# A change to a kernel

A Trainium2 kernel in raw Bass. Each change is traced through the code before it is run; then its result is given, and at the end why.

## The inputs

From the reference program:

~~~python
D_MODEL = 1024
BATCH = 1
SEQ = 512
DEPTH = 2
HEAD_DIM = 64
ROPE_THETA = 10000.0
NORM_EPS = 1e-6
BLOCK = 128
A_HEADS = 6
IDX_HEADS = 8
IDX_DIM = 64
TOPK_MAX = 256
B_GROUPS = ((128, 1), (512, 4), (2048, 16))
B_HEADS_PER_GROUP = 4
B_HEADS = B_HEADS_PER_GROUP * len(B_GROUPS)
C_HEADS = 8
C_KV_HEADS = 2
C_WINDOW = 128
N_BRANCHES = 3
D_FF = 4 * D_MODEL
IN_WIDTHS = (A_HEADS * HEAD_DIM, HEAD_DIM, HEAD_DIM,
             IDX_HEADS * IDX_DIM, IDX_DIM, IDX_HEADS,
             B_HEADS * HEAD_DIM, B_HEADS * HEAD_DIM, B_HEADS * HEAD_DIM,
             C_HEADS * HEAD_DIM, C_KV_HEADS * HEAD_DIM, C_KV_HEADS * HEAD_DIM,
             N_BRANCHES * D_MODEL)
IN_WIDTH = sum(IN_WIDTHS)
SB_HEADS = 4
MLA_HEADS = 4
RWKV_HEADS = 8
SB_WIDTH = SB_HEADS * HEAD_DIM
MLA_WIDTH = MLA_HEADS * HEAD_DIM
RWKV_WIDTH = RWKV_HEADS * HEAD_DIM
MIX_WIDTH = SB_WIDTH + MLA_WIDTH + RWKV_WIDTH
MLA_Q_LORA = 192
MLA_KV_LORA = 128
MLA_NOPE_DIM = 64
MLA_ROPE_DIM = 32
def setup_inputs(seed=0):
    out = dict(first_inputs(seed))
    for name, value in second_inputs(seed + 1).items():
        if name != "x":
            out[name + "_2"] = value
    return out
def setup_inputs(seed=0):
    import zlib
    import numpy as np
    out = dict(_drawn_inputs(seed))
    spreads = {}
    factors = {'idx_k_norm': 3.262,
     'sinks': 8.0,
     'mla_q_norm_2': 8.0,
     'mla_kv_norm_2': 8.0,
     'rwkv_w2_2': 3.809,
     'rwkv_a0_2': 6.695,
     'rwkv_gn_g_2': 8.0,
     'rwkv_gn_b_2': 8.0,
     'ffn_conv_b_2': 8.0}
    for name, (base, spread) in spreads.items():
        noise = np.random.default_rng([zlib.crc32(name.encode()), seed]).standard_normal(out[name].shape)
        drawn = base * np.exp(spread * noise) if base else spread * noise
        out[name] = __import__('jax').numpy.asarray(drawn.astype(out[name].dtype))
    for name, factor in factors.items():
        out[name] = (out[name] * factor).astype(out[name].dtype)
    return out
~~~

## The kernel

This version passes the check below. Parts that the changes do not touch are left out, as marked.

~~~python
from contextlib import ExitStack
import numpy as np
import concourse.bass as bass
from concourse import mybir
F32 = mybir.dt.float32
F32R = mybir.dt.float32r
I32 = mybir.dt.int32
ALU = mybir.AluOpType
ACT = mybir.ActivationFunctionType
AX_X = mybir.AxisListType.X
P = 128
L = 512
D = 1024
DC = D // P
TB = L // P
DEPTH = 2
HD = 64
A_HEADS, IDX_HEADS, B_GROUP_HEADS, C_HEADS = 6, 8, 4, 8
# ... lines 19 to 21 left out
NEG = -1.0e30
TAKEN = -3.0e38
ALPHA = float((2 * DEPTH) ** 0.25)
T_IK, T_AQ, T_AK, T_IQ, T_BQ, T_BK, T_CQ, T_CK = 0, 1, 4, 5, 9, 15, 21, 25
N_QK = 27
# ... lines 27 to 40 left out
P1_ATTN, P1_MLP, P1_IK, P1_SINK, P1_FINAL, P1_NSINK = 0, 8, 16, 17, 25, 40
N_P1 = 33
C1_INV, C1_SIGN, C1_ID, C1_ONE, C1_BLK, C1_CAUSAL, C1_WIN, C1_DIL = 0, 1, 2, 130, 258, 386, 514, 770
C1_DIL16 = C1_DIL + 4 * L
# ... lines 45 to 47 left out
QW = NOPE + RD
# ... lines 49 to 70 left out
    def up(self, instruction, by=1):
        instruction.then_inc(self.sem, by)
        self.n += by
        return self.sem, self.base + self.n
class Banks:
    def __init__(self, start=0, count=8):
        self.fills, self.at, self.next, self.count = [start] * 8, {}, 0, count
    def plan(self, name):
        b = self.next
        self.next = (b + 1) % self.count
        self.fills[b] += 1
        self.at[name] = (b, self.fills[b], 0)
    def plan_body(self, names, times):
        at = []
        before = list(self.fills)
# ... lines 86 to 94 left out
def build(nc, d, debug=False, stop=None):
    ctx = ExitStack()
    with ctx:
# ... lines 98 to 102 left out
        def sb(name, shape, dt=F32):
# ... lines 104 to 109 left out
        cst = place("cst", 4096, 4800)
        prm = place("prm", 8896, 200)
        small = place("small", 9096, 64)
        ctx.enter_context(nc.sbuf_tensor("fence", [P, ROOM], F32))
        ps = ctx.enter_context(nc.psum_tensor("ps", [P, 8, L], F32))
# ... lines 115 to 124 left out
        for turn, names in enumerate((SHARED + EVEN, SHARED + ODD)):
            sems = []
            own = [sem(f"{n}_{turn}") for n in ("act_own", "dve_own", "loaded")]
            sets.append((sems, [sem(f"bank{b}_full_{turn}") for b in range(8)], [sem(f"bank{b}_read_{turn}") for b in range(8)],
                         [sem(f"raw{i}_landed_{turn}") for i in range(4)], {n: sem(f"{n}_{turn}") for n in names}, *own))
        stored = sem("stored")
        sems, full, read, landed, S, act_own, dve_own, loaded = sets[0]
        def close_block():
# ... lines 133 to 135 left out
            sems, full, read, landed, S, act_own, dve_own, loaded = sets[1 if sems is sets[0][0] else 0]
# ... lines 137 to 140 left out
        causal = cst[:, C1_CAUSAL:C1_CAUSAL + P]
        u_hi, u_lo = place("u_hi", 9160, DC, L, dt=F32R), place("u_lo", 13256, DC, L, dt=F32R)
        qk = place("qk", 34488, N_QK, L)
# ... lines 144 to 151 left out
        pt = place("pt", 31176, 2, 1536)
        score = place("score", 7176, 3, L)
# ... lines 154 to 167 left out
        def banks_counted(sy):
            for b in range(8):
                sy.sem_inc(read[b], 1)
                sy.sem_inc(full[b], 1)
        def come_ahead(sy):
            for j in range(2):
                sy.sem_inc(landed[j], 16)
        def bank_to_fill(pe, jobs, name, it=None):
            b, n, per = jobs.at[name]
            if per:
                pe.wait_ge(read[b], it * per + (n - 1))
            elif n > 1:
                pe.wait_ge(read[b], n - 1)
            return b
        def bank_filled(eng, jobs, name, it=None):
            b, n, per = jobs.at[name]
            eng.wait_ge(full[b], it * per + n if per else n)
            return b
        def read_of(jobs, name, it=None):
            b, n, per = jobs.at[name]
            return read[b], (it * per + n if per else n)
# ... lines 189 to 219 left out
        def token_inverse(dve, jobs, name, own, roots=1, eps=1e-6):
            b = bank_filled(dve, jobs, name)
            nc.vector.tensor_scalar(token_cols, ps[:, b, 0:2 * TB:2], 1.0 / D, eps, ALU.mult, ALU.add).then_inc(read[b], 1)
            dve.wait_ge(S["root"], roots)
            dve.wait_ge(*own.up(nc.vector.reciprocal(token_cols, token_cols)))
            nc.vector.tensor_copy(flat[:, :, :], token_cols.unsqueeze(2).to_broadcast([P, TB, P])).then_inc(S["spread"], 1)
        def token_turn(pe, last_read=None):
# ... lines 227 to 231 left out
            m.then_inc(S["turned"], 1)
# ... lines 233 to 257 left out
        def norm_apply(dve, gain, r, x, dst=None, lo=False):
# ... lines 259 to 278 left out
        def split_w_hi(act, W, k, count, width=2048):
            raw, hi, lo = W
            nc.scalar.activation(hi[:, k % 2, 0:width], raw[:, k % raw.shape[1], 0:width], ACT.Copy).then_inc(S["w_hi"], 1)
# ... lines 282 to 299 left out
        def dense_tile(pe, jobs, name, W, k, half, first_wait=None, it=None, x=None, first=0):
# ... lines 301 to 304 left out
            for c in range(DC):
                if first_wait is not None:
# ... lines 307 to 317 left out
        def w1_pieces(layer, i):
# ... lines 319 to 321 left out
            if k >= S1_V:
                first = i if i % 2 else i - 1
                to = WA_raw[:, i % 4, :].rearrange("p (k c) -> p k c", c=512)
                rows = slice((i - first) * DC // 2, (i - first + 1) * DC // 2)
# ... lines 326 to 334 left out
        def fetch_next(sy, layer):
            sy.dma_start(prm[:, 0:N_P1], d["prm1"][layer:layer + 1].rearrange("a p c -> p (a c)")).then_inc(S["ahead"], 16)
# ... lines 337 to 351 left out
        def fetch_next2(sy, layer, room):
            sy.wait_ge(S["kept_prm"], 1)
            sy.dma_start(prm[:, 0:N_P2], d["prm2"][layer:layer + 1].rearrange("a p c -> p (a c)")).then_inc(S["ahead"], 16)
# ... lines 355 to 373 left out
        jobs = Banks()
        jobs.plan("sum")
        with nc.Block() as block:
            @block.sync
            def _(sy):
                sy.dma_start(swp[:, 0, :].bitcast(I32), d["pos"]).then_inc(landed[0], 16)
                sy.dma_start(cst[:, 0:C1_ID], d["cst1"][:, 0:C1_ID]).then_inc(landed[0], 16)
                for c in range(DC):
                    sy.dma_start(h[:, c, :], d["x"][c]).then_inc(loaded, 16)
                sy.dma_start(cst[:, C1_ID:C1_CAUSAL], d["cst1"][:, C1_ID:C1_CAUSAL]).then_inc(landed[1], 16)
                fetch_next(sy, 0)
                sy.dma_start(cst[:, C1_CAUSAL:N_C1], d["cst1"][:, C1_CAUSAL:N_C1]).then_inc(landed[2], 16)
# ... lines 386 to 396 left out
            def _(dve, jobs=jobs):
# ... lines 398 to 407 left out
                for dst, quarter in ((sin, 0.0), (cos, 0.25)):
# ... lines 409 to 423 left out
                    nc.vector.tensor_scalar(dst, dst, -3.1415925, None, ALU.max).then_inc(S["rope_arg"], 1)
# ... lines 425 to 428 left out
                nc.vector.tensor_scalar(sin, sin, cst[:, C1_SIGN:C1_SIGN + 1], None, ALU.mult).then_inc(dve_own, 1)
            @block.scalar
            def _(act, jobs=jobs):
                def wave(n, dst):
                    act.wait_ge(S["rope_arg"], n + 1)
                    nc.scalar.activation(dst, dst, ACT.Sin).then_inc(S["rope_sin"], 1)
# ... lines 435 to 443 left out
        for layer in range(DEPTH):
# ... lines 445 to 489 left out
            with nc.Block() as block:
# ... lines 491 to 500 left out
                def _(pe, jobs=jobs):
# ... lines 502 to 513 left out
                    def values(i, s):
                        for kh in range(2):
                            slab_ready(pe, i + kh)
                            w_hi, w_lo = (w.rearrange("p (k c) -> p k c", c=512)[:, :, 0:V_WIDTH[s]]
                                          for w in (WA_hi[:, (i + kh) % 3, :], WA_lo[:, (i + kh) % 4, :]))
                            for tb in range(TB):
                                b = bank_to_fill(pe, jobs, ("v", s, tb)) if kh == 0 else jobs.at["v", s, tb][0]
                                tok = slice(tb, L, TB) if s == 1 else slice(tb * P, (tb + 1) * P)
                                for k in range(DC // 2):
                                    c = kh * DC // 2 + k
                                    m = product3(ps[:, b, 0:V_WIDTH[s]], u_hi[:, c, tok], u_lo[:, c, tok], w_hi[:, k, :], w_lo[:, k, :],
                                                 c == 0, c == DC - 1)
                                if kh == 1:
                                    m.then_inc(full[b], 1)
                                elif (s, tb) == (0, TB - 1):
                                    m.then_inc(S["v_half"], 1)
                                if (s, kh, tb) == (0, 0, 0):
                                    b = bank_to_fill(pe, jobs, "ik_sum")
                                    pe.wait_ge(S["ik_squared"], 1)
                                    nc.tensor.matmul(ps[:, b, :], blk, iksq, start=True, stop=True).then_inc(full[b], 1)
                    def index(b, hp):
                        if b == 1:
                            pe.wait_ge(S["roped"], 1 + TILES.index(T_IQ + hp))
                        for e in range(2):
                            bank = bank_to_fill(pe, jobs, ("index", b, 2 * hp + e))
                            r = slice(HD * e, HD * e + HD)
                            nc.tensor.matmul(ps[:, bank, 0:(b + 1) * P], qk[r, T_IQ + hp, b * P:(b + 1) * P],
                                             qk[r, T_IK, 0:(b + 1) * P], start=True, stop=True).then_inc(full[bank], 1)
# ... lines 542 to 555 left out
                def _(act, jobs=jobs):
                    act.sem_inc(S["w_hi"], AHEAD)
# ... lines 558 to 567 left out
                    def index(b, hp):
                        for e in range(2):
# ... lines 570 to 573 left out
                            nc.scalar.activation(rel[:, e, 0:(b + 1) * P], ps[:, bank, 0:(b + 1) * P], ACT.Relu,
                                                 scale=HD ** -0.5).then_inc(read[bank], 1)
                    for i, k in enumerate(SLABS):
                        if i in VPAIR:
# ... lines 578 to 583 left out
                            for tb in range(TB):
# ... lines 585 to 587 left out
                                else:
# ... lines 589 to 592 left out
                                    nc.scalar.activation(iw[:, tb, :], ps[:, b, at + 3 * HD:at + 3 * HD + IDX_HEADS], ACT.Copy,
                                                         scale=IDX_HEADS ** -0.5).then_inc(read[b], 1)
# ... lines 595 to 617 left out
                def _(dve, jobs=jobs):
# ... lines 619 to 624 left out
                    def rope(i, t, src, done):
                        dve.wait_ge(S["swapped"], 4 * (i + 1))
                        nc.vector.tensor_tensor(qk[:, t, :], src, cos, ALU.mult).then_inc(*done[:2])
                        dve.wait_ge(*own.up(nc.vector.tensor_tensor(halves[:, i % 2, :], halves[:, i % 2, :], sin, ALU.mult)))
                        dve.wait_ge(done[0], done[2])
                        if t in SHARED_TILE:
                            lower, upper = slice(0, HD), slice(HD, P)
                            for to, row, frm in ((SHARED_TILE[t], upper, upper), (SHARED_TILE[t], lower, upper), (t, upper, lower)):
                                dve.wait_ge(*own.up(nc.vector.tensor_tensor(qk[row, to, :], qk[frm, t, :], halves[frm, i % 2, :],
# ... lines 634 to 642 left out
                    def index(b, hp):
                        w = (b + 1) * P
                        for e in range(2):
# ... lines 646 to 651 left out
                            if hd == 0:
                                nc.vector.tensor_scalar(score[:, b - 1, 0:w], rel[:, e, 0:w], iw[:, b, hd:hd + 1], None,
                                                        ALU.mult).then_inc(S["iscored"], 1)
                            else:
                                dve.wait_ge(S["iscored"], i)
                                nc.vector.scalar_tensor_tensor(score[:, b - 1, 0:w], rel[:, e, 0:w], iw[:, b, hd:hd + 1],
                                                               score[:, b - 1, 0:w], ALU.mult, ALU.add).then_inc(S["iscored"], 1)
                        if hp == IDX_HEADS // 2 - 1:
                            dve.wait_ge(S["iscored"], IDX_HEADS * b)
                            dve.wait_ge(*own.up(nc.vector.tensor_tensor(score[:, b - 1, b * P:w], score[:, b - 1, b * P:w],
                                                                        causal, ALU.add)))
                    def topk():
                        for b in range(1, TB):
                            row = score[:, b - 1, 0:(b + 1) * P]
                            for _ in range(TOPK // 8):
                                yield b
                                dve.wait_ge(*own.up(nc.vector.max(out=small[:, 32:40], in_=row)))
                                dve.wait_ge(*own.up(nc.vector.match_replace(out=row, in_to_replace=small[:, 32:40],
                                                                            in_values=row, imm_value=TAKEN)))
                            dve.wait_ge(*own.up(nc.vector.tensor_scalar(row, row, TAKEN / 2, NEG, ALU.is_gt, ALU.mult)))
# ... lines 672 to 675 left out
                    nc.vector.tensor_scalar(rstd, ps[:, b, :], 1.0 / HD, 1e-6, ALU.mult, ALU.add).then_inc(read[b], 1)
                    dve.wait_ge(S["root"], 1)
                    dve.wait_ge(*own.up(nc.vector.reciprocal(rstd, rstd)))
                    nc.vector.scalar_tensor_tensor(ikn[0:HD], ikn[0:HD], prm[0:HD, P1_IK:P1_IK + 1], rstd[0:HD], ALU.mult, ALU.mult)\
# ... lines 680 to 683 left out
                    for n, t in enumerate(TILES):
                        if n < 2:
                            continue
# ... lines 687 to 689 left out
                        for _ in range(2 + n % 2):
                            if row is not None and n - 1 >= INDEX_AT[row * IDX_HEADS // 2 - 1]:
                                row = next(picks, None)
                    while row is not None:
                        row = next(picks, None)
            close_block()
            b_units = [("B", j, r) for r in range(TB) for j in range(B_GROUP_HEADS // 2)]
            c_units = [("C", j, b) for b in range(TB) for j in range(C_HEADS // 2)]
            a_units = [("A", j, b) for b in range(TB) for j in range(A_HEADS // 2)]
            units = []
            for i, unit in enumerate(b_units):
                units += [unit, *c_units[2 * i:2 * i + 2], *a_units[3 * i // 2:3 * (i + 1) // 2]]
            def unit_width(unit):
                br, hd, b = unit
                return 6 * P if br == "B" else min(b + 1, 2) * P if br == "C" else (b + 1) * P
            def steps():
                for k in range(len(units) + 5):
                    yield [k - lag if 0 <= k - lag < len(units) else None for lag in (0, 1, 3, 4, 5)]
            FIRST = 1024
            BY_DVE = [k for k, unit in enumerate(units) if unit[0] == "B" or k >= len(units) - 2]
            SHARED = [k for k in BY_DVE if units[k][0] == "B"]
            def heads_of_dve(k):
                return 0 if k not in BY_DVE else 1 if k in SHARED else 2
            def heads_of_pool(k):
                return 2 - heads_of_dve(k)
            def turned(k):
# ... lines 716 to 731 stand in the diff
            def half(hd):
                return slice(HD * (hd % 2), HD * (hd % 2) + HD)
            def exps(k):
                return sc[k % 4], unit_width(units[k])
            def per_unit(at, k):
                return small[:, at + 2 * (k % 4):at + 2 * (k % 4) + 2]
            MIN_AT, DEN_AT, INV_AT, SINK_AT, PART_AT = 0, 8, 16, 24, 32
            def turn_done(eng, jobs, k):
                bank, n, _ = jobs.at["pt", k, len(turned(k)) - 1]
                eng.wait_ge(full[bank], n)
            with nc.Block() as block:
                @block.sync
                def _(sy, jobs=jobs):
                    last_b = max(k for k, unit in enumerate(units) if unit[0] == "B")
                    for e in range(2):
                        bank, n, _ = jobs.at["logits", last_b, 1, e]
                        sy.wait_ge(full[bank], n)
                    fetch_ahead(sy, WC[0], d["w1"], S1_MERGE, SLOT)
                @block.tensor
                def _(pe, jobs=jobs):
                    def logits(k):
# ... lines 753 to 758 stand in the diff
                                if br == "A":
                                    nc.tensor.matmul(ps[:, bank, 0:w], qk[r, T_AQ + j, b * P:(b + 1) * P],
                                                     qk[r, T_AK, 0:w], start=True, stop=True).then_inc(full[bank], 1)
                                elif br == "C":
# ... lines 763 to 778 stand in the diff
                        for part, cs in enumerate(turned(k)):
                            last, mine = cs[-1] // n, heads_of_dve(k)
                            if mine:
                                pe.wait_ge(S["scaled_dve"], sum(map(heads_of_dve, range(k))) + min(last + 1, mine))
                            if last >= mine:
                                pe.wait_ge(S["scaled"], sum(map(heads_of_pool, range(k))) + last + 1 - mine)
                            bank = bank_to_fill(pe, jobs, ("pt", k, part))
                            for c in cs:
                                out, src = ps[:, bank, (c % 4) * P:(c % 4 + 1) * P], x[:, c // n, c % n * P:(c % n + 1) * P]
                                m = nc.tensor.transpose(out, src, ident)
                            m.then_inc(full[bank], 1)
                    def values(k):
                        br, j, b = units[k]
                        n = unit_width(units[k]) // P
                        for part in range(len(turned(k))):
                            pe.wait_ge(*read_of(jobs, ("pt", k, part)))
                        bank = bank_to_fill(pe, jobs, ("o", k))
                        for c in range(n):
                            for e in range(2):
                                hd = 2 * j + e
                                if br == "A":
                                    v = av[:, c, :]
                                elif br == "C":
                                    v = cv[:, b + 1 - n + c, hd // 4 * HD:(hd // 4 + 1) * HD]
                                elif c < 4:
                                    v = bv[:, c, hd * HD:(hd + 1) * HD]
                                else:
                                    v = bv[:, b, (4 * (c - 3) + hd) * HD:(4 * (c - 3) + hd + 1) * HD]
# ... lines 807 to 819 stand in the diff
                        b, m, _ = jobs.at["o", k - 2]
                        eng.wait_ge(full[b], m)
                    cs = turned(k)[part]
                    return bank, pt[:, k % 2, cs[0] * P:(cs[-1] + 1) * P], ps[:, bank, 0:len(cs) * P]
                def pt_by_dve(k):
                    return units[k][0] == "B"
                @block.scalar
                def _(act, jobs=jobs):
                    for s0, s1, s2, s3, s4 in steps():
                        if s1 is not None:
                            k = s1
                            x, w = exps(k)
                            act.wait_ge(S["row_min"], k + 1)
                            if units[k][0] == "C":
                                nc.scalar.activation(per_unit(SINK_AT, k), per_unit(SINK_AT, k), ACT.Exp)
                            for e in range(2):
                                nc.scalar.activation(x[:, e, 0:w], x[:, e, 0:w], ACT.Exp, bias=per_unit(MIN_AT, k)[:, e:e + 1],
                                                     scale=-1.0, accum_out=per_unit(DEN_AT, k)[:, e:e + 1]).then_inc(S["exped"], 1)
                        if s4 is not None:
                            k = s4
                            bank = bank_filled(act, jobs, ("o", k))
                            tile, cols = o_place(units[k])
                            nc.scalar.activation(o_hi[:, tile, cols], ps[:, bank, 0:P], ACT.Copy).then_inc(S["o_kept"], 1)
                        if s2 == len(units) - 4:
                            act.wait_ge(S["ahead"], 32)
                            nc.scalar.activation(WC[1][:, 0, 0:FIRST], WC[0][:, 0, 0:FIRST], ACT.Copy).then_inc(S["first_hi"], 1)
                        if s2 is not None and not pt_by_dve(s2):
                            for part in range(len(turned(s2))):
                                bank, dst, src = pt_copy(act, jobs, s2, part)
                                nc.scalar.activation(dst, src, ACT.Copy).then_inc(read[bank], 1)
                @block.gpsimd
                def _(pool, jobs=jobs):
                    for k in range(len(units)):
                        x, w = exps(k)
                        if not heads_of_pool(k):
                            continue
                        pool.wait_ge(S["den_ready"], k + 1)
                        for e in range(heads_of_dve(k), 2):
                            nc.gpsimd.tensor_scalar(x[:, e, 0:w], x[:, e, 0:w], per_unit(INV_AT, k)[:, e:e + 1], None, ALU.mult)\
                              .then_inc(S["scaled"], 1)
                @block.vector
                def _(dve, jobs=jobs):
# ... lines 862 to 904 stand in the diff
                            tile, cols = o_place(units[k])
                            dve.wait_ge(S["o_kept"], k + 1)
                            nc.vector.tensor_tensor(o_lo[:, tile, cols], ps[:, bank, 0:P], o_hi[:, tile, cols].bitcast(F32),
                                                    ALU.subtract).then_inc(read[bank], 1)
                        if s2 is not None and pt_by_dve(s2):
# ... lines 910 to 915 stand in the diff
                            dve.wait_ge(S["exped"], 2 * (k + 1))
                            if units[k][0] == "C":
                                dve.wait_ge(*own.up(nc.vector.tensor_tensor(den, den, per_unit(SINK_AT, k), ALU.add)))
                            nc.vector.reciprocal(per_unit(INV_AT, k), den).then_inc(S["den_ready"], 1)
                            if k in BY_DVE:
                                x, w = exps(k)
                                dve.wait_ge(S["den_ready"], k + 1)
                                for e in range(heads_of_dve(k)):
                                    nc.vector.tensor_scalar(x[:, e, 0:w], x[:, e, 0:w], per_unit(INV_AT, k)[:, e:e + 1], None, ALU.mult)\
                                      .then_inc(S["scaled_dve"], 1)
                            if k == len(units) - 1:
                                dve.wait_ge(S["first_hi"], 1)
                                nc.vector.tensor_tensor(WC[2][:, 0, 0:FIRST], WC[0][:, 0, 0:FIRST], WC[1][:, 0, 0:FIRST].bitcast(F32),
                                                        ALU.subtract)
            close_block()
            m_hi, m_lo = place("m_hi", 26568, DC, L, dt=F32R), place("m_lo", 30664, DC, L, dt=F32R)
            gate, gtmp = place("gate", 34760, 3, L), place("gtmp", 36296, 3, L)
            BR = {0: (0, 3), 1: (3, 2), 2: (5, 4)}
            jobs = Banks(start=1)
            jobs.plan_body([(w, q, j) for q in range(2) for w in ("gate", "branch") for j in range(3)], DC // 2)
            for n in range(DC):
                jobs.plan(("wo", n))
            jobs.plan("sum")
            N_C = N_MERGE + N_WO
# ... lines 940 to 942 left out
            with nc.Block() as block:
# ... lines 944 to 1032 left out
                def _(dve, jobs=jobs):
                    dve.sem_inc(S["gated"], 1)
                    dve.sem_inc(S["m_lo"], 1)
# ... lines 1036 to 1065 left out
                    for n in range(DC):
# ... lines 1067 to 1069 left out
                        dve.sem_inc(S["h_ready"], 1)
# ... lines 1071 to 1090 left out
            with nc.Block() as block:
                @block.sync
                def _(sy, jobs=jobs):
# ... lines 1094 to 1097 left out
                    sy.sem_inc(S["slab_used"], 1)
# ... lines 1099 to 1108 left out
                    else:
                        for c in (slice(0, C1_ID), slice(C2_CAUSAL, C2_SIN)):
                            sy.dma_start(cst[:, c], d["cst2"][:, c]).then_inc(loaded, 16)
                        for to, frm in ((slice(0, 96), slice(0, 96)), (slice(96, P), slice(64, 96))):
                            sy.dma_start(cst[to, C2_SIN:N_C2], d["cst2"][frm, C2_SIN:N_C2]).then_inc(loaded, 16)
# ... lines 1114 to 1126 left out
                            dense_tile(pe, jobs, ("up", t), WF, t // 2, t % 2, it=hf)
# ... lines 1128 to 1174 left out
                def _(act, jobs=jobs):
                    act.sem_inc(S["w_hi"], AHEAD)
# ... lines 1177 to 1204 left out
                def _(pool):
                    pool.sem_inc(S["w_lo"], AHEAD)
# ... lines 1207 to 1213 left out
                    if layer == DEPTH - 1:
# ... lines 1215 to 1220 left out
                        nc.gpsimd.tensor_copy(i4[HD:P, :, 0, :], i4[HD:P, :, 1, :]).then_inc(S["k_ready"], 1)
# ... lines 1222 to 1224 left out
                def _(dve, jobs=jobs):
                    dve.sem_inc(S["hid_sq"], 2)
# ... lines 1227 to 1232 left out
                    for hf in range(2):
                        for t in range(HF):
# ... lines 1235 to 1241 left out
                            dve.sem_inc(S["hid_sq"], 1)
# ... lines 1243 to 1245 left out
                        for n in range(DC):
                            b = bank_filled(dve, jobs, ("down", n), hf)
                            nc.vector.tensor_tensor(h[:, n, :], h[:, n, :], ps[:, b, :], ALU.add).then_inc(read[b], 1)
                            if hf == 1:
                                dve.wait_ge(*read_of(jobs, ("down", n), hf))
                                dve.sem_inc(S["h_ready"], 1)
# ... lines 1252 to 1274 left out
        before = place("before", 15304, PAIRS, L)[:, :, :]
# ... lines 1276 to 1286 left out
        for layer in range(DEPTH):
# ... lines 1288 to 1317 left out
            with nc.Block() as block:
# ... lines 1319 to 1394 left out
                def _(act, jobs=jobs):
# ... lines 1396 to 1402 left out
                    act.sem_inc(S["w_hi"], AHEAD)
                    for c in range(DC):
                        act.wait_ge(S["normed"], c + 1)
                        for dst, done in ((u_hi, "u_hi"), (h, "ln_out")):
                            nc.scalar.activation(dst[:, c, :], h[:, c, :], ACT.Identity,
                                                 bias=small[:, NORM_SHIFT + c:NORM_SHIFT + c + 1]).then_inc(S[done], 1)
                            act.wait_ge(S["u_hi"], c + 1)
                    act.wait_ge(S["prm_ready"], 1)
                    for n, t in enumerate(TILES):
                        b = bank_filled(act, jobs, ("t", t))
                        if t < T2_RW:
                            dst = [sbqk[:, 0, :], sbqk[:, 1, :], sbqk[:, 2, :], sbqk[:, 3, :], cq[:, 0, :], cq[:, 1, :],
                                   ckv][t]
                            nc.scalar.activation(dst, ps[:, b, :], ACT.Copy).then_inc(read[b], 1)
# ... lines 1417 to 1429 left out
                        for at, dst, src in ((T2_CQ, msq[:, 0, :], cq[:, 0, :]), (T2_CQ + 1, msq[0:64, 1, :], cq[0:64, 1, :]),
                                             (T2_CKV, msq[:, 2, :], ckv)):
                            if t == at:
                                act.wait_ge(*read_of(jobs, ("t", t)))
                                nc.scalar.activation(dst, src, ACT.Square).then_inc(S["mla_squared"], 1)
# ... lines 1435 to 1557 left out
            ROW_MIN, ROW_DEN, ROW_INV = 0, 8, 16
# ... lines 1559 to 1574 left out
            with nc.Block() as block:
                @block.tensor
                def _(pe, jobs=jobs):
                    for what, a in STEPS:
# ... lines 1579 to 1601 left out
                        if what == "O":
                            pe.wait_ge(S["sb_weight"], 2 * a + 2)
                            b = bank_to_fill(pe, jobs, ("O", a))
                            for c in range(TB):
                                for e in range(2):
                                    hd = 2 * a + e
                                    i = nc.tensor.matmul(ps[half(hd), b, c * P:L], sbv[:, c, hd * HD:(hd + 1) * HD],
                                                         zs[e][:, zcols(c)], start=(c == 0), stop=(c == TB - 1),
                                                         skip_group_check=True)
# ... lines 1611 to 1660 left out
                def _(act, jobs=jobs):
                    own = Signal(act_own)
                    for what, a in STEPS:
                        if what == "A":
# ... lines 1665 to 1670 left out
                            nc.scalar.activation(sp[a % 2], sp[a % 2], ACT.Exp, scale=-1.0).then_inc(S["sb_exp"], 1)
# ... lines 1672 to 1677 left out
                        if what == "Q":
                            t = QUARTER[a]
                            act.wait_ge(S["scanned"], PAIRS)
                            nc.scalar.activation(grow[a], since[:, :, t], ACT.Exp, scale=-DECAY).then_inc(S["first_exp"], 1)
                            nc.scalar.activation(before[:, :, t], before[:, :, t], ACT.Exp, scale=DECAY).then_inc(S["first_exp"], 1)
# ... lines 1683 to 1690 left out
                        if what == "K":
                            b = bank_filled(act, jobs, ("K", a))
                            nc.scalar.activation(mk[0:HD, 2 * a, :], ps[0:HD, b, :], ACT.Copy)
                            nc.scalar.activation(mk[0:HD, 2 * a + 1, :], ps[HD:P, b, :], ACT.Copy).then_inc(read[b], 1)
# ... lines 1695 to 1698 left out
                        if what == "E":
                            for e in range(2):
                                act.wait_ge(*read_of(jobs, ("G", a, e)))
                                nc.scalar.activation(logits_of(a, e), logits_of(a, e), ACT.Exp, bias=per_pair(ROW_MIN, a)[:, e:e + 1],
                                                     scale=-1.0, accum_out=per_pair(ROW_DEN, a)[:, e:e + 1]).then_inc(S["exped"], 1)
# ... lines 1704 to 1739 left out
                def _(dve, jobs=jobs):
# ... lines 1741 to 1743 left out
                    for what, a in STEPS:
                        if what == "Z":
# ... lines 1746 to 1748 left out
                            for e in range(2):
                                for g in ZGROUPS:
                                    b = bank_filled(dve, jobs, ("z", 2 * a + e, g))
                                    x = zs[e][:, zgroup(g)]
                                    nc.vector.tensor_scalar(x, ps[:, b, 0:x.shape[1]], HD ** -0.5, None, ALU.mult).then_inc(read[b], 1)
# ... lines 1754 to 1778 left out
                        if what == "G":
                            w = unit(a)[2]
                            for e in range(2):
# ... lines 1782 to 1785 left out
                                nc.vector.tensor_tensor_reduce(out=logits_of(a, e), in0=ps[:, b, 0:w],
                                                               in1=cst[:, C2_CAUSAL + L - w:C2_CAUSAL + L],
                                                               scale=-(QW ** -0.5), scalar=-NEG, op0=ALU.add, op1=ALU.min,
                                                               accum_out=per_pair(ROW_MIN, a)[:, e:e + 1]).then_inc(read[b], 1)
# ... lines 1790 to 1834 left out
            def mask(c):
# ... lines 1836 to 1849 left out
            AFTER = {"p2": ("ip2", ALU.add), "mt": ("q2", ALU.subtract), "m2": ("im2", ALU.add)}
# ... lines 1851 to 1931 left out
            def front_pe(pe, jobs, g, what):
                b = bank_to_fill(pe, jobs, (what, g))
                src = dict(a=alpha, b=beta, k=rk, r=rr, v=rv)
# ... lines 1935 to 1946 left out
            def front_dve(dve, jobs, g, what):
# ... lines 1948 to 1950 left out
                src = blocks(ps[:, b, :])
# ... lines 1952 to 2078 left out
            with nc.Block() as block:
# ... lines 2080 to 2085 left out
                def _(pe, jobs=jobs):
                    for what in FRONT:
                        front_pe(pe, jobs, 0, what)
                    for g in range(NR + 1):
                        for s in range(len(SOLVE)):
                            if g < NR:
                                for res, lhs, rhs, _ in SOLVE[s]:
# ... lines 2093 to 2095 left out
                                    for j in range(2 * PAIRS):
                                        at = slice(j * CH, (j + 1) * CH)
                                        for r in ROWS:
                                            m = nc.tensor.matmul(ps[r, b, at], T(lhs, g)[r, at], T(rhs, g)[r, at],
                                                                 start=(j == 0), stop=(j == 2 * PAIRS - 1),
                                                                 skip_group_check=True)
# ... lines 2102 to 2111 left out
                def _(act, jobs=jobs):
# ... lines 2113 to 2121 left out
                    for g in range(NR + 1):
                        for s in range(len(SOLVE)):
# ... lines 2124 to 2128 left out
                            if g > 0:
                                what, c = CHAIN[s], 2 * (g - 1) + s // 4
                                if what in "rx":
                                    b = bank_filled(act, jobs, (what, c))
                                    nc.scalar.activation(rbuf if what == "r" else xbuf, ps[:, b, 0:PAIRS * CH], ACT.Copy,
                                                         scale=-1.0 if what == "r" else 1.0).then_inc(read[b], 1)
# ... lines 2135 to 2160 left out
                def _(dve, jobs=jobs):
# ... lines 2162 to 2172 left out
                    for g in range(NR + 1):
                        for s in range(len(SOLVE)):
                            if g < NR:
                                for res, _, _, who in SOLVE[s]:
                                    if who != "act":
                                        b = bank_filled(dve, jobs, (res, g))
                                        dst = inv[g % 2] if res == "inv" else T(res, g)
# ... lines 2180 to 2184 left out
                                for res, *_ in SOLVE[s]:
                                    if res in AFTER:
                                        dst, op = AFTER[res]
# ... lines 2188 to 2322 left out
            with nc.Block() as block:
# ... lines 2324 to 2398 left out
                            dense_tile(pe, jobs, ("up", j), W2, j, 1, it=it)
# ... lines 2400 to 2403 left out
                        dense_tile(pe, jobs, ("up", f"t{j}"), W2, j, 1)
# ... lines 2405 to 2440 left out
                def _(act, jobs=jobs):
                    act.sem_inc(S["gelu"], 1)
                    for k in range(4):
                        act.wait_ge(landed[k], 16)
                        src = W2[0][:, k, :] if k < 2 else WO_raw[:, k, :]
# ... lines 2446 to 2456 left out
                    def pair(conv, up, k, it, j, landings, m=-1):
                        b = bank_filled(act, jobs, conv, it)
                        act.wait_ge(S["gelu"], k + 1)
                        nc.scalar.activation(cv2, ps[:, b, :], ACT.Identity, bias=col(P2_CB, k),
                                             scale=col(P2_CW + 2 * FF2, k)).then_inc(S["mixed"], 1)
# ... lines 2462 to 2525 left out
                def _(dve, jobs=jobs):
                    own = Signal(dve_own)
                    def wo_lo(k):
                        src = W2[0][:, k, :] if k < 2 else WO_raw[:, k, :]
# ... lines 2530 to 2637 left out
def _first_weights(w_in, w_a, w_b, w_c, w_o, w_up, w_down):
    o = W_OFF
    r = lambda name, n, at=0: list(range(o[name] + at, o[name] + at + n))
    qk = (r("ik", 64) * 2 + r("aq", 384) + r("ak", 64) * 2 + r("iq", 512) + r("bq", 768) + r("bk", 768) + r("cq", 512)
# ... lines 2642 to 2648 left out
        cut = lambda w, c0: w[:, c0 + n * P:c0 + (n + 1) * P].reshape(-1, P, P).transpose(1, 0, 2).reshape(P, -1)
# ... lines 2650 to 2653 left out
    for half in range(2):
# ... lines 2655 to 2660 left out
def _first_constants():
# ... lines 2662 to 2671 left out
    s2 = np.arange(2 * P)[None] - P
# ... lines 2673 to 2726 left out
def layout(x):
# ... lines 2728 to 2735 left out
    prm = np.zeros((DEPTH, P, N_P1), np.float32)
    for l in range(DEPTH):
        prm[l, :, P1_ATTN:P1_ATTN + 8] = _columns(f("attn_norm")[l])
        prm[l, :, P1_MLP:P1_MLP + 8] = _columns(f("mlp_norm")[l])
        prm[l, :, P1_IK] = np.tile(f("idx_k_norm")[l], 2)
# ... lines 2741 to 2747 left out
    prm = np.zeros((DEPTH, P, N_P2), np.float32)
# ... lines 2749 to 2772 left out
~~~

## The check

Each version is built for the chip and then run in the instruction-level simulator with its race detector on. The run must end, and the outputs must be finite and agree with the reference within bounds. A version can fail by a data race, a semaphore race, a deadlock, NaN or inf, wrong values, a read of memory that it has not written, or a refusal by the build. The simulator fills memory that was never written with NaN and refuses most reads of bytes that still belong to an earlier tile.

## Change 1, to the kernel above

~~~diff
--- before.py
+++ after.py
@@ -716,16 +716,20 @@
                 n = 2 * unit_width(units[k]) // P
                 return [range(at, min(at + 4, n)) for at in range(0, n, 4)]
             jobs = Banks()
-            for s0, s1, s2, s3, s4 in steps():
-                if s0 is not None:
-                    for part in range(2 if units[s0][0] == "B" else 1):
+            def products():
+                for n, (s0, s1, s2, s3, s4) in enumerate(steps()):
+                    kinds = (("logits", s0), ("turn", s2), ("values", s3))
+                    yield from (x for x in (kinds if n % 2 == 0 else kinds[::-1]) if x[1] is not None)
+            for what, k in products():
+                if what == "logits":
+                    for part in range(2 if units[k][0] == "B" else 1):
                         for e in range(2):
-                            jobs.plan(("logits", s0, part, e))
-                if s2 is not None:
-                    for part in range(len(turned(s2))):
-                        jobs.plan(("pt", s2, part))
-                if s3 is not None:
-                    jobs.plan(("o", s3))
+                            jobs.plan(("logits", k, part, e))
+                if what == "turn":
+                    for part in range(len(turned(k))):
+                        jobs.plan(("pt", k, part))
+                if what == "values":
+                    jobs.plan(("o", k))
             def o_place(unit):
                 br, j, b = unit
                 return {"A": 0, "B": 3, "C": 5}[br] + j, (slice(b, L, TB) if br == "B" else slice(b * P, (b + 1) * P))
@@ -753,6 +757,17 @@
                         br, j, b = units[k]
                         w = unit_width(units[k])
                         for part in range(2 if br == "B" else 1):
+                            if part == 1:
+                                banks = [bank_to_fill(pe, jobs, ("logits", k, part, e)) for e in range(2)]
+                                rows = slice(b, L, TB)
+                                for g in (1, 2):
+                                    for e, bank in enumerate(banks):
+                                        m = nc.tensor.matmul(ps[:, bank, (g - 1) * P:g * P], qk[half(e), T_BQ + 2 * g + j, rows],
+                                                             qk[half(e), T_BK + 2 * g + j, rows], start=(g == 1), stop=(g == 2),
+                                                             skip_group_check=True)
+                                        if g == 2:
+                                            m.then_inc(full[bank], 1)
+                                continue
                             for e in range(2):
                                 bank = bank_to_fill(pe, jobs, ("logits", k, part, e))
                                 r = half(e)
@@ -763,16 +778,9 @@
                                     nc.tensor.matmul(ps[:, bank, 0:w], qk[r, T_CQ + j, b * P:(b + 1) * P],
                                                      qk[r, T_CK + j // 2, (b + 1) * P - w:(b + 1) * P],
                                                      start=True, stop=True).then_inc(full[bank], 1)
-                                elif part == 0:
+                                else:
                                     nc.tensor.matmul(ps[:, bank, :], qk[r, T_BQ + j, b:L:TB], qk[r, T_BK + j, :],
                                                      start=True, stop=True).then_inc(full[bank], 1)
-                                else:
-                                    for g in (1, 2):
-                                        rows = slice(b, L, TB)
-                                        m = nc.tensor.matmul(ps[:, bank, (g - 1) * P:g * P], qk[r, T_BQ + 2 * g + j, rows],
-                                                             qk[r, T_BK + 2 * g + j, rows], start=(g == 1), stop=(g == 2),
-                                                             skip_group_check=True)
-                                    m.then_inc(full[bank], 1)
                     def turn(k):
                         x, w = exps(k)
                         n = w // P
@@ -807,13 +815,13 @@
                                 m = nc.tensor.matmul(ps[half(e), bank, 0:P], v, pt[:, k % 2, (e * n + c) * P:(e * n + c + 1) * P],
                                                      start=(c == 0), stop=(c == n - 1), skip_group_check=True)
                         m.then_inc(full[bank], 1)
-                    for s0, s1, s2, s3, s4 in steps():
-                        if s0 is not None:
-                            logits(s0)
-                        if s2 is not None:
-                            turn(s2)
-                        if s3 is not None:
-                            values(s3)
+                    for what, k in products():
+                        if what == "logits":
+                            logits(k)
+                        if what == "turn":
+                            turn(k)
+                        if what == "values":
+                            values(k)
                 def pt_copy(eng, jobs, k, part):
                     bank = bank_filled(eng, jobs, ("pt", k, part))
                     if k >= 2:
@@ -862,43 +870,42 @@
                     own = Signal(dve_own)
                     dve.wait_ge(*own.up(nc.vector.tensor_scalar(prm[:, P1_NSINK:P1_NSINK + C_HEADS],
                                                                 prm[:, P1_SINK:P1_SINK + C_HEADS], -1.0, None, ALU.mult)))
-                    for s0, s1, s2, s3, s4 in steps():
-                        if s0 is not None:
-                            k = s0
-                            br, j, b = units[k]
-                            x, w = exps(k)
-                            if k >= 4:
-                                turn_done(dve, jobs, k - 4)
-                            mn = per_unit(MIN_AT, k)
-                            part0, part1 = (small[:, PART_AT + 4 * (k % 2) + 2 * i:PART_AT + 4 * (k % 2) + 2 * i + 2] for i in range(2))
-                            if br == "B":
-                                mask = [cst[:, C1_DIL + b * L:C1_DIL + (b + 1) * L], cst[:, C1_DIL16:C1_DIL16 + 256]]
-                            elif br == "C":
-                                mask = [cst[:, C1_WIN + 256 - w:C1_WIN + 256]]
-                            else:
-                                mask = [causal if b == 0 else score[:, b - 1, 0:w]]
-                            for part, m in enumerate(mask):
-                                n = m.shape[1]
-                                for e in range(2):
-                                    bank = bank_filled(dve, jobs, ("logits", k, part, e))
-                                    out = (mn if br == "A" else part1 if part else part0)[:, e:e + 1]
-                                    i = nc.vector.tensor_tensor_reduce(out=x[:, e, part * L:part * L + n], in0=ps[:, bank, 0:n], in1=m,
-                                                                       scale=-(HD ** -0.5), scalar=-NEG, op0=ALU.add, op1=ALU.min,
-                                                                       accum_out=out)
-                                    i.then_inc(read[bank], 1)
-                            for part in range(len(mask)):
-                                for e in range(2):
-                                    dve.wait_ge(*read_of(jobs, ("logits", k, part, e)))
-                            if br == "B":
-                                nc.vector.tensor_tensor(mn, part0, part1, ALU.min).then_inc(S["row_min"], 1)
-                            elif br == "C":
-                                sink = slice(2 * j, 2 * j + 2)
-                                dve.wait_ge(*own.up(nc.vector.tensor_tensor(mn, part0, prm[:, P1_NSINK:P1_NSINK + C_HEADS][:, sink],
-                                                                            ALU.min)))
-                                nc.vector.tensor_tensor(per_unit(SINK_AT, k), mn, prm[:, P1_SINK:P1_SINK + C_HEADS][:, sink],
-                                                        ALU.add).then_inc(S["row_min"], 1)
-                            else:
-                                dve.sem_inc(S["row_min"], 1)
+                    def reduce(k):
+                        br, j, b = units[k]
+                        x, w = exps(k)
+                        if k >= 4:
+                            turn_done(dve, jobs, k - 4)
+                        mn = per_unit(MIN_AT, k)
+                        part0, part1 = (small[:, PART_AT + 4 * (k % 2) + 2 * i:PART_AT + 4 * (k % 2) + 2 * i + 2] for i in range(2))
+                        if br == "B":
+                            mask = [cst[:, C1_DIL + b * L:C1_DIL + (b + 1) * L], cst[:, C1_DIL16:C1_DIL16 + 256]]
+                        elif br == "C":
+                            mask = [cst[:, C1_WIN + 256 - w:C1_WIN + 256]]
+                        else:
+                            mask = [causal if b == 0 else score[:, b - 1, 0:w]]
+                        for part, m in enumerate(mask):
+                            n = m.shape[1]
+                            for e in range(2):
+                                bank = bank_filled(dve, jobs, ("logits", k, part, e))
+                                out = (mn if br == "A" else part1 if part else part0)[:, e:e + 1]
+                                i = nc.vector.tensor_tensor_reduce(out=x[:, e, part * L:part * L + n], in0=ps[:, bank, 0:n], in1=m,
+                                                                   scale=-(HD ** -0.5), scalar=-NEG, op0=ALU.add, op1=ALU.min,
+                                                                   accum_out=out)
+                                i.then_inc(read[bank], 1)
+                        for part in range(len(mask)):
+                            for e in range(2):
+                                dve.wait_ge(*read_of(jobs, ("logits", k, part, e)))
+                        if br == "B":
+                            nc.vector.tensor_tensor(mn, part0, part1, ALU.min).then_inc(S["row_min"], 1)
+                        elif br == "C":
+                            sink = slice(2 * j, 2 * j + 2)
+                            dve.wait_ge(*own.up(nc.vector.tensor_tensor(mn, part0, prm[:, P1_NSINK:P1_NSINK + C_HEADS][:, sink],
+                                                                        ALU.min)))
+                            nc.vector.tensor_tensor(per_unit(SINK_AT, k), mn, prm[:, P1_SINK:P1_SINK + C_HEADS][:, sink],
+                                                    ALU.add).then_inc(S["row_min"], 1)
+                        else:
+                            dve.sem_inc(S["row_min"], 1)
+                    def take(s2, s4):
                         if s4 is not None:
                             k = s4
                             bank = bank_filled(dve, jobs, ("o", k))
@@ -910,6 +917,13 @@
                             for part in range(len(turned(s2))):
                                 bank, dst, src = pt_copy(dve, jobs, s2, part)
                                 nc.vector.tensor_copy(dst, src).then_inc(read[bank], 1)
+                    for n, (s0, s1, s2, s3, s4) in enumerate(steps()):
+                        if n % 2 == 1:
+                            take(s2, s4)
+                        if s0 is not None:
+                            reduce(s0)
+                        if n % 2 == 0:
+                            take(s2, s4)
                         if s1 is not None:
                             k = s1
                             den = per_unit(DEN_AT, k)
~~~

### Trace

1. Hunks in order.
- Planning loop: replaced by a generator `products()` that yields logits, turn, values on even steps and values, turn, logits on odd steps. It touches `Banks.plan`, the 8 PSUM banks, and the `full`/`read` counts.
- Two hunks in `logits(k)`: part 1 of a B unit takes both banks first, then issues g=1 for both heads, then g=2 for both, with `full[bank]` raised on g=2. The old part-1 branch goes.
- PE driver: iterates over `products()`.
- DVE: the reduction of `s0` becomes `reduce(k)`. The `o_lo` subtraction and the B `pt` copies become `take(s2, s4)`, called before `reduce` on odd steps and after it on even steps.

2. Step arithmetic. `steps()` uses lags (0, 1, 3, 4, 5), so at step n: s0=n, s1=n-1, s2=n-3, s3=n-4, s4=n-5. `len(units)` is 8 B + 16 C + 12 A = 36. The slices `a_units[3 * i // 2:3 * (i + 1) // 2]` hold 1, 2, 1, 2, ... units. The numbering is therefore B0 C1 C2 A3 | B4 C5 C6 A7 A8 | B9 C10 C11 A12 | B13 C14 C15 A16 A17 | B18 C19 C20 A21 | B22 and so on.

3. Jobs per unit. Logits: 4 banks for B, 2 for A or C. Turn: `n = 2 * unit_width // P` is 12 for B, hence 3 parts. C has at most 4 chunks, hence 1 part; A has 2(b+1), hence 1 or 2 parts. Values: 1.

4. New part-1 matmuls: do the interleaved groups disturb each other? The two heads write different entries of `banks`, and plan order gives consecutive logits jobs different banks. In each bank g=1 has `start=True` and g=2 writes other columns without start. The Trainium skill's PSUM page says a start clears the bits of its own bank only, so g=2 overwrites where the bit is clear. Each bank's increment sits on its last matmul, and matmuls complete in program order. The values are unchanged. `half(e)` equals the former `r`. Taking both banks before filling the first adds a wait on the second bank, and that bank's previous reader does not need part 1's first bank, unless the ordering in step 7 intervenes.

5. Do the counts still match? Plan and PE both walk `products()`, so fills per bank come in planned order. `bank_to_fill` waits for `read[b] >= n - 1`, and each fill is followed by one read increment before the next fill. No wait can be met by a later read.

6. Reuse of `sc` and `pt`. `reduce(k)` overwrites `sc[k % 4]` after `turn_done` of k-4; turn(k-4) is issued on PE at step k-1, ahead of logits(k) in both parities. `pt_copy(k)` waits for `full` of o(k-2), whose values job is at PE step k+2, before turn(k) at step k+3. DVE copies B's `pt` at step k+3; values(k) waits for `read_of` at step k+4. All of these look backwards. ACT at step n needs `row_min` n, set by `reduce(n-1)` in DVE's step n-1, also backwards. `scaled_dve` for unit k comes at DVE step k+1, well before turn(k). What remains is bank turnover.

7. Bank turnover: who frees the bank of a values job issued on an odd step? At odd m PE issues values(m-4), turn(m-3), logits(m); at even m+1 it starts with logits(m+1). The o bank of m-4 is released only by
`nc.vector.tensor_tensor(o_lo[:, tile, cols], ps[:, bank, 0:P], ..., ALU.subtract).then_inc(read[bank], 1)`
in `take(s2, s4)` with s4=m-4, that is at DVE step m+1. That step is even, so `reduce(m+1)` runs before `take`. `reduce(m+1)` waits on `bank_filled(dve, jobs, ("logits", k, part, e))` for every part. Question: can logits(m+1) need the o bank of m-4?

8. Count from values(m-4) as job 0. The turn jobs are 1..t, logits(m) follow, then logits(m+1). `self.next = (b + 1) % self.count` with count 8 makes job 8 reuse job 0's bank. The cycle closes if t + l(m) + l(m+1) >= 8. That needs a B unit at m or m+1 (4+2=6) and t >= 2.

9. Candidates with m odd:
- m=3 (B4 next): turn(0) has t=3, but values(-1) does not exist, so nothing is held.
- m=9 (B9): turn(6) is C, t=1; 1+4+2 = 7, fits.
- m=13 (B13): turn(10) is C; 7, fits.
- m=17 (B18 next): turn(14) is C; 1+2+4 = 7, fits.
- m=21 (B22 next): turn(18) is B, t=3; 3+2+4 = 9, does not fit.

10. m=21 by hand. PE step 21: values(17) is job 0 in bank X; turn(18) parts 0..2 are jobs 1-3; logits(21) are jobs 4 and 5. PE step 22: logits(22) part 0 are jobs 6 and 7; part 1 are jobs 8 and 9. Job 8 falls in bank X, and the line `banks = [bank_to_fill(pe, jobs, ("logits", k, part, e)) for e in range(2)]` waits for `read[X]` to include the read of o(17).

11. DVE side. Step 21 is odd: `take(18, 16)` reads o(16) and copies the `pt` of B18, then `reduce(21)`, then the s1 work of unit 20. Step 22 is even: `reduce(22)` consumes the part-0 banks, then waits in `bank_filled` for part 1, e=0, in bank X. `take(19, 17)`, which holds the read of o(17), stands behind it in the DVE queue. PE waits for that read; DVE waits for that fill.

12. Can another engine raise `read[X]`? ACT at s4=17 copies `o_hi` and increments only `o_kept`; its `read[bank]` increments are for `pt` copies of other banks. Pool touches `scaled` only. So nothing breaks the cycle. The previous order had reduce before take with values last in the PE step; here the odd-step reversal puts values ahead of two sets of logits.

13. Remaining places. On odd DVE steps `take` needs turn(n-3) and values(n-5), both issued by PE before logits(n), so that side does not lock. Beyond m=21, m=27 has turn(24), a C, and m=31 has turn(28), also a C; both fit in 7.

14. Weighing: step 7's cycle depends only on program order and bank numbers, so it is met on every schedule, in layer 0's attention block at step 22. No race or wrong value is found before it. The forecast is that the run stops with PE waiting on `read[X]` and DVE on `full[X]`.

Verdict before the run: it deadlocks (chance of passing: 3 in 100).

### Result

The version deadlocked.

~~~text
DeadlockException: Deadlock detected!
simulate(): machine quiescent with 21 timeline(s) still parked — deadlock:
  core 0 I-2056: parked on SemWait { wait: SyncWait { sync_type: semaphore, id: 103, ant_name: Some("bank0_full_0"), wait_mode: sem_ge_imm, wait_value: Some(20), wait_reg: None }, receive_overhead_ns: 0 }
  core 0 I-2481: parked on SemWait { wait: SyncWait { sync_type: semaphore, id: 118, ant_name: Some("bank7_read_0"), wait_mode: sem_ge_imm, wait_value: Some(12), wait_reg: None }, receive_overhead_ns: 12 }
  core 0 I-3052: parked on SemWait { wait: SyncWait { sync_type: semaphore, id: 104, ant_name: Some("bank1_full_0"), wait_mode: sem_ge_imm, wait_value: Some(14), wait_reg: None }, receive_overhead_ns: 4 }
  core 0 I-3258: parked on SemWait { wait: SyncWait { sync_type: semaphore, id: 149, ant_name: Some("den_ready_0"), wait_mode: sem_ge_imm, wait_value: Some(22), wait_reg: None }, receive_overhead_ns: 35 }
[cut]
~~~

## Trying a fix

Steps 10 to 12 found it: X is bank 7. PE's `bank7_read_0` >= 12 is the read of o(17); DVE's line is cut. `den_ready_0` >= 22 is Pool at unit 21, `bank1_full_0` >= 14 ACT at turn(19), `bank0_full_0` >= 20 sync. The o read must precede `reduce(22)`.

~~~diff
--- before.py
+++ after.py
@@ -919,10 +919,9 @@
                                 nc.vector.tensor_copy(dst, src).then_inc(read[bank], 1)
                     for n, (s0, s1, s2, s3, s4) in enumerate(steps()):
-                        if n % 2 == 1:
-                            take(s2, s4)
+                        take(s2 if n % 2 == 1 else None, s4)
                         if s0 is not None:
                             reduce(s0)
                         if n % 2 == 0:
-                            take(s2, s4)
+                            take(s2, None)
                         if s1 is not None:
                             k = s1
~~~

Every o bank from an earlier PE step is now read before `reduce(n)`. Earlier `pt` and logits banks are free by then too, and one step plans at most eight jobs, so none wraps onto its own step. The early read needs ACT's `o_kept`, which needs only `row_min` from `reduce(n-1)`. Counts, values and the alternating `pt` copies stay. A race that the deadlock hid after step 22 is the remaining, small risk. Chance of passing: 93 in 100.

The patched version passed the check.

The pass confirms that reading each o bank before `reduce` breaks the cycle; the patched version was not run on a chip. It cures the fault and keeps `products()` and the alternating `pt` copies, but gives up the late o read on all even steps, though step 22 alone needed it. The forecast's "needs only `row_min`" is false: ACT's copy also waits in `bank_filled` for the o fill.

## Why change 1 failed

The rule comes from the code: `bank_to_fill` waits until the bank's earlier fill has been read, and DVE runs its queue in order. In the first kernel values came last in a PE step, so at most four logits jobs followed before the read that frees its bank, too few to come round to that bank.

A chip would hang too: the hang page of the Trainium skill names unsatisfiable semaphore waits as a cause.

The trace in hindsight. The forecast of a deadlock was right. Step 10 decided it, and steps 11 and 12 hold with it. The sums of steps 9 and 13 recount correctly: seven jobs follow at m = 9, 13, 17, 27 and 31, nine at m = 21. Step 8 rightly rules out every other m: without a B unit's logits at m or m + 1, at most 3 + 2 + 2 = 7 jobs follow, as at m = 7 and m = 25. The patched version passed with only the order of the o read and `reduce` changed on even steps, which bears out the order named in step 11. "Layer 0" in step 14 is not named by the message.

To carry over. When in-order engines have their per-step work reordered around a ring of PSUM banks, count the bank fills between each producer and the next reuse of its bank, and check that the read that frees the bank is not queued behind a wait for that reuse. Test every step where the unit sizes differ, since here only one step of 41 closed the cycle.
